# Reordering of norm and square-sum work on the scalar and vector engines in the software-pipelined mix phase

A Trainium2 kernel in raw Bass, reviewed for correctness before it was run.

## The reference

~~~python
import jax, jax.numpy as jnp
from jax import lax
import numpy as np
D_MODEL = 1024
BATCH = 1
SEQ = 1024
DEPTH = 1
N_MEM = 256
HEAD_DIM = 64
MIX_WIDTH = D_MODEL
NSA_HEADS = (MIX_WIDTH // 2) // HEAD_DIM
NSA_KV_GROUPS = 2
NSA_HPG = NSA_HEADS // NSA_KV_GROUPS
NSA_WIDTH = NSA_HEADS * HEAD_DIM
NSA_KV_WIDTH = NSA_KV_GROUPS * HEAD_DIM
CMP_BLOCK = 32
CMP_STRIDE = 16
CMP_HIDDEN = 2 * HEAD_DIM
SEL_BLOCK = 64
SEL_TOPK = 8
WINDOW = 512
Q_BLOCK = 128
RET_HEADS = (MIX_WIDTH - NSA_WIDTH) // HEAD_DIM
RET_WIDTH = RET_HEADS * HEAD_DIM
RET_CHUNK = 128
ROPE_BASE = 10000.0
PROJ_WIDTH = NSA_WIDTH + 6 * NSA_KV_WIDTH + 3 * NSA_HEADS + 4 * RET_WIDTH
PROJ_SPLIT_POINTS = (NSA_WIDTH, NSA_WIDTH + 6 * NSA_KV_WIDTH,
                     NSA_WIDTH + 6 * NSA_KV_WIDTH + 3 * NSA_HEADS)
MEM_HEADS = 4
MEM_WIDTH = MEM_HEADS * HEAD_DIM
N_GROUPS = 4
EXPERTS_PER_GROUP = 8
N_EXPERTS = N_GROUPS * EXPERTS_PER_GROUP
TOP_K_IN_GROUP = 2
EXPERT_FF = D_MODEL // 4
MOE_BLOCK = 128
EPS = 1e-6
NEG_INF = -1e30
FORCE_SCORE = 1e9
kernel_name = 'hymba_nsa_retention_hmoe_layer'
def rms_norm(x, g):
    xf = x.astype(jnp.float32)
    y = xf * lax.rsqrt(jnp.mean(xf * xf, axis=-1, keepdims=True) + EPS)
    return (y * g.astype(jnp.float32)).astype(x.dtype)
def masked_softmax(s, mask):
    s = jnp.where(mask, s.astype(jnp.float32), NEG_INF)
    m = jnp.max(s, axis=-1, keepdims=True)
    p = jnp.exp(s - m) * mask
    return p / jnp.maximum(jnp.sum(p, axis=-1, keepdims=True), 1e-30)
def compress_blocks(kv, pos, w1, w2):
    B, S, G, Dh = kv.shape
    n_c = (S - CMP_BLOCK) // CMP_STRIDE + 1
    idx = np.arange(n_c)[:, None] * CMP_STRIDE + np.arange(CMP_BLOCK)[None, :]
    blk = kv[:, idx] + pos[None, None, :, None, :]
    blk = jnp.moveaxis(blk, 3, 2).reshape(B, n_c, G, CMP_BLOCK * Dh)
    return jax.nn.silu(blk @ w1) @ w2
def sel_from_cmp_matrix(n_c, n_sel):
    c0 = np.arange(n_c) * CMP_STRIDE
    s0 = np.arange(n_sel) * SEL_BLOCK
    ov = np.minimum(c0[None, :] + CMP_BLOCK, s0[:, None] + SEL_BLOCK) - np.maximum(c0[None, :], s0[:, None])
    return (np.clip(ov, 0, None) / CMP_BLOCK).astype(np.float32)
def nsa_mixer(q, kc, vc, ks, vs, kw, vw, gates, q_norm, kc_norm, ks_norm, kw_norm,
              pos_k, pos_v, ck_w1, ck_w2, cv_w1, cv_w2):
    B, S = q.shape[:2]
    G, R, Dh = NSA_KV_GROUPS, NSA_HPG, HEAD_DIM
    q = rms_norm(q.reshape(B, S, G, R, Dh), q_norm) * (Dh ** -0.5)
    t_pos = jnp.arange(S)
    kcmp = rms_norm(compress_blocks(kc, pos_k, ck_w1, ck_w2), kc_norm)
    vcmp = compress_blocks(vc, pos_v, cv_w1, cv_w2)
    n_c = kcmp.shape[1]
    c_end = jnp.arange(n_c) * CMP_STRIDE + CMP_BLOCK - 1
    cmask = c_end[None, :] <= t_pos[:, None]
    s_c = jnp.einsum('bsgrd,bcgd->bsgrc', q, kcmp)
    p_c = masked_softmax(s_c, cmask[None, :, None, None, :])
    o_cmp = jnp.einsum('bsgrc,bcgd->bsgrd', p_c.astype(vcmp.dtype), vcmp)
    n_sel = S // SEL_BLOCK
    m_sc = jnp.asarray(sel_from_cmp_matrix(n_c, n_sel))
    imp = jnp.einsum('bsgrc,jc->bsgj', p_c, m_sc)
    blk_id = jnp.arange(n_sel)[None, :]
    cur = (t_pos // SEL_BLOCK)[:, None]
    forced = (blk_id == 0) | (blk_id == cur) | (blk_id == cur - 1)
    future = blk_id > cur
    imp = jnp.where(forced[None, :, None, :], FORCE_SCORE,
                    jnp.where(future[None, :, None, :], NEG_INF, imp))
    k_top = min(SEL_TOPK, n_sel)
    _, sel_idx = lax.top_k(imp, k_top)
    ks = rms_norm(ks, ks_norm)
    kw = rms_norm(kw, kw_norm)
    k_blocks = ks.reshape(B, n_sel, SEL_BLOCK, G, Dh).transpose(0, 3, 1, 2, 4)
    v_blocks = vs.reshape(B, n_sel, SEL_BLOCK, G, Dh).transpose(0, 3, 1, 2, 4)
    kw_pad = jnp.pad(kw, ((0, 0), (WINDOW, 0), (0, 0), (0, 0)))
    vw_pad = jnp.pad(vw, ((0, 0), (WINDOW, 0), (0, 0), (0, 0)))
    nq = S // Q_BLOCK
    q_blocks = q.reshape(B, nq, Q_BLOCK, G, R, Dh).transpose(1, 0, 2, 3, 4, 5)
    idx_blocks = sel_idx.reshape(B, nq, Q_BLOCK, G, k_top).transpose(1, 0, 3, 2, 4)
    gather = jax.vmap(jax.vmap(lambda kb, ib: kb[ib]))
    def block_attn(args):
        i, qb, ib = args
        t = i * Q_BLOCK + jnp.arange(Q_BLOCK)
        ksel = gather(k_blocks, ib).reshape(B, G, Q_BLOCK, k_top * SEL_BLOCK, Dh)
        vsel = gather(v_blocks, ib).reshape(B, G, Q_BLOCK, k_top * SEL_BLOCK, Dh)
        kpos = (ib[..., None] * SEL_BLOCK + jnp.arange(SEL_BLOCK)).reshape(B, G, Q_BLOCK, k_top * SEL_BLOCK)
        smask = (kpos <= t[None, None, :, None]).transpose(0, 2, 1, 3)[:, :, :, None, :]
        s_s = jnp.einsum('bqgrd,bgqkd->bqgrk', qb, ksel)
        p_s = masked_softmax(s_s, smask)
        o_s = jnp.einsum('bqgrk,bgqkd->bqgrd', p_s.astype(vsel.dtype), vsel)
        kwin = lax.dynamic_slice_in_dim(kw_pad, i * Q_BLOCK, Q_BLOCK + WINDOW, axis=1)
        vwin = lax.dynamic_slice_in_dim(vw_pad, i * Q_BLOCK, Q_BLOCK + WINDOW, axis=1)
        wpos = i * Q_BLOCK - WINDOW + jnp.arange(Q_BLOCK + WINDOW)
        diff = t[:, None] - wpos[None, :]
        wmask = (wpos[None, :] >= 0) & (diff >= 0) & (diff < WINDOW)
        s_w = jnp.einsum('bqgrd,bkgd->bqgrk', qb, kwin)
        p_w = masked_softmax(s_w, wmask[None, :, None, None, :])
        o_w = jnp.einsum('bqgrk,bkgd->bqgrd', p_w.astype(vwin.dtype), vwin)
        return o_s, o_w
    o_sel, o_win = lax.map(block_attn, (jnp.arange(nq), q_blocks, idx_blocks))
    o_sel = o_sel.transpose(1, 0, 2, 3, 4, 5).reshape(B, S, G, R, Dh)
    o_win = o_win.transpose(1, 0, 2, 3, 4, 5).reshape(B, S, G, R, Dh)
    g = jax.nn.sigmoid(gates.astype(jnp.float32)).reshape(B, S, G, R, 3).astype(o_cmp.dtype)
    out = g[..., 0:1] * o_cmp + g[..., 1:2] * o_sel + g[..., 2:3] * o_win
    return out.reshape(B, S, NSA_HEADS, Dh)
def rotary(x, pos):
    half = x.shape[-1] // 2
    inv_freq = ROPE_BASE ** (-jnp.arange(half, dtype=jnp.float32) / half)
    ang = pos.astype(jnp.float32)[:, None] * inv_freq[None, :]
    cos, sin = jnp.cos(ang)[None, :, None, :], jnp.sin(ang)[None, :, None, :]
    x1, x2 = x[..., :half], x[..., half:]
    return jnp.concatenate([x1 * cos - x2 * sin, x1 * sin + x2 * cos], axis=-1)
def retention_mixer(q, k, v, g, out_norm):
    B, S = q.shape[:2]
    H, Dh, C = RET_HEADS, HEAD_DIM, RET_CHUNK
    f32 = jnp.float32
    pos = jnp.arange(S)
    q = rotary(q.reshape(B, S, H, Dh).astype(f32), pos)
    k = rotary(k.reshape(B, S, H, Dh).astype(f32), pos) * (Dh ** -0.5)
    v = v.reshape(B, S, H, Dh).astype(f32)
    log_gamma = jnp.log1p(-jnp.power(2.0, -5.0 - jnp.arange(H, dtype=f32)))
    n_ch = S // C
    i = jnp.arange(C, dtype=f32)
    rel = i[:, None] - i[None, :]
    decay = jnp.where(rel >= 0, jnp.exp(jnp.maximum(rel, 0.0)[None] * log_gamma[:, None, None]), 0.0)
    qc = q.reshape(B, n_ch, C, H, Dh)
    kc = k.reshape(B, n_ch, C, H, Dh)
    vc = v.reshape(B, n_ch, C, H, Dh)
    inner = jnp.einsum('bnihd,bnjhd->bnhij', qc, kc) * decay[None, None]
    o_inner = jnp.einsum('bnhij,bnjhd->bnihd', inner, vc)
    xi = jnp.exp((i + 1.0)[:, None] * log_gamma[None, :])
    zeta = jnp.exp((C - 1.0 - i)[:, None] * log_gamma[None, :])
    gamma_c = jnp.exp(C * log_gamma)
    def step(state, xs):
        qn, kn, vn = xs
        cross = jnp.einsum('bihd,bhde->bihe', qn, state) * xi[None, :, :, None]
        state = gamma_c[None, :, None, None] * state + jnp.einsum('bjhd,bjhe->bhde', kn * zeta[None, :, :, None], vn)
        return state, cross
    state0 = jnp.zeros((B, H, Dh, Dh), f32)
    _, o_cross = lax.scan(step, state0, (qc.transpose(1, 0, 2, 3, 4), kc.transpose(1, 0, 2, 3, 4), vc.transpose(1, 0, 2, 3, 4)))
    y = (o_inner + o_cross.transpose(1, 0, 2, 3, 4)).reshape(B, S, H, Dh)
    mu = jnp.mean(y, axis=-1, keepdims=True)
    var = jnp.mean(jnp.square(y - mu), axis=-1, keepdims=True)
    y = (y - mu) * lax.rsqrt(var + EPS) * out_norm.astype(f32).reshape(H, Dh)
    return (jax.nn.silu(g.astype(f32)).reshape(B, S, H, Dh) * y).astype(g.dtype)
def memory_cross_attention(x, mem, norm_x, norm_mem, wq, wkv, q_norm, k_norm, wo):
    B, S, _ = x.shape
    M = mem.shape[1]
    h = rms_norm(x, norm_x)
    hm = rms_norm(mem, norm_mem)
    q = rms_norm((h @ wq).reshape(B, S, MEM_HEADS, HEAD_DIM), q_norm) * (HEAD_DIM ** -0.5)
    k, v = jnp.split(hm @ wkv, 2, axis=-1)
    k = rms_norm(k.reshape(B, M, MEM_HEADS, HEAD_DIM), k_norm)
    v = v.reshape(B, M, MEM_HEADS, HEAD_DIM)
    p = jax.nn.softmax(jnp.einsum('bshd,bmhd->bhsm', q, k).astype(jnp.float32), axis=-1)
    o = jnp.einsum('bhsm,bmhd->bshd', p.astype(v.dtype), v).reshape(B, S, MEM_WIDTH)
    return o @ wo
def hierarchical_moe(x, norm_g, w_rg, b_rg, w_re, b_re, w_gate, w_up, w_down):
    B, S, Dm = x.shape
    T = B * S
    K = TOP_K_IN_GROUP
    h = rms_norm(x, norm_g).reshape(T, Dm)
    g_logits = (h @ w_rg).astype(jnp.float32) + b_rg.astype(jnp.float32)
    g_prob = jax.nn.softmax(g_logits, axis=-1)
    grp = jnp.argmax(g_logits, axis=-1)
    g_w = jnp.take_along_axis(g_prob, grp[:, None], axis=-1)
    e_all = jnp.einsum('td,gde->tge', h, w_re).astype(jnp.float32) + b_re.astype(jnp.float32)
    e_logits = jnp.take_along_axis(e_all, grp[:, None, None], axis=1)[:, 0]
    top_val, top_local = lax.top_k(e_logits, K)
    e_w = jax.nn.softmax(top_val, axis=-1) * g_w
    expert_id = grp[:, None] * EXPERTS_PER_GROUP + top_local
    A = T * K
    flat_e = expert_id.reshape(A)
    flat_tok = jnp.repeat(jnp.arange(T, dtype=jnp.int32), K)
    flat_w = e_w.reshape(A)
    order = jnp.argsort(flat_e)
    se, stok, sw = flat_e[order], flat_tok[order], flat_w[order]
    counts = jnp.bincount(flat_e, length=N_EXPERTS)
    start = jnp.cumsum(counts) - counts
    padded = (counts + MOE_BLOCK - 1) // MOE_BLOCK * MOE_BLOCK
    pend = jnp.cumsum(padded)
    pstart = pend - padded
    dest = pstart[se] + jnp.arange(A) - start[se]
    P = A + N_EXPERTS * MOE_BLOCK
    n_blocks = P // MOE_BLOCK
    row_tok = jnp.full((P,), T, jnp.int32).at[dest].set(stok)
    row_w = jnp.zeros((P,), h.dtype).at[dest].set(sw.astype(h.dtype))
    blk_e = jnp.minimum(jnp.searchsorted(pend, jnp.arange(n_blocks) * MOE_BLOCK, side='right'), N_EXPERTS - 1)
    h_pad = jnp.concatenate([h, jnp.zeros((1, Dm), h.dtype)], axis=0)
    x_rows = h_pad[row_tok].reshape(n_blocks, MOE_BLOCK, Dm)
    def expert_block(args):
        xb, e = args
        return (jax.nn.silu(xb @ w_gate[e]) * (xb @ w_up[e])) @ w_down[e]
    y_rows = lax.map(expert_block, (x_rows, blk_e)).reshape(P, Dm)
    y = jax.ops.segment_sum(y_rows * row_w[:, None], row_tok, num_segments=T + 1)[:T]
    return y.reshape(B, S, Dm)
def setup_inputs(seed: int = 0) -> dict:
    key = jax.random.key(seed)
    keys = iter(jax.random.split(key, 48))
    f32 = jnp.float32
    L, Dh, D = DEPTH, HEAD_DIM, D_MODEL
    def nrm(shape, scale):
        return jax.random.normal(next(keys), shape, f32) * scale
    def gain(shape):
        return 1.0 + nrm(shape, 0.02)
    return {
        'x': nrm((BATCH, SEQ, D), 1.0),
        'mem': nrm((BATCH, N_MEM, D), 1.0),
        'mix_norm': gain((L, D)),
        'w_in': nrm((L, D, PROJ_WIDTH), D ** -0.5),
        'nsa_q_norm': gain((L, Dh)),
        'nsa_kcmp_norm': gain((L, Dh)),
        'nsa_ksel_norm': gain((L, Dh)),
        'nsa_kwin_norm': gain((L, Dh)),
        'cmp_pos_k': nrm((L, CMP_BLOCK, Dh), 0.1),
        'cmp_pos_v': nrm((L, CMP_BLOCK, Dh), 0.1),
        'cmp_k_w1': nrm((L, CMP_BLOCK * Dh, CMP_HIDDEN), (CMP_BLOCK * Dh) ** -0.5),
        'cmp_k_w2': nrm((L, CMP_HIDDEN, Dh), CMP_HIDDEN ** -0.5),
        'cmp_v_w1': nrm((L, CMP_BLOCK * Dh, CMP_HIDDEN), (CMP_BLOCK * Dh) ** -0.5),
        'cmp_v_w2': nrm((L, CMP_HIDDEN, Dh), CMP_HIDDEN ** -0.5),
        'nsa_out_norm': gain((L, NSA_WIDTH)),
        'ret_out_norm': gain((L, RET_WIDTH)),
        'w_out': nrm((L, MIX_WIDTH, D), MIX_WIDTH ** -0.5),
        'mem_x_norm': gain((L, D)),
        'mem_kv_norm': gain((L, D)),
        'mem_wq': nrm((L, D, MEM_WIDTH), D ** -0.5),
        'mem_wkv': nrm((L, D, 2 * MEM_WIDTH), D ** -0.5),
        'mem_q_norm': gain((L, Dh)),
        'mem_k_norm': gain((L, Dh)),
        'mem_wo': nrm((L, MEM_WIDTH, D), MEM_WIDTH ** -0.5),
        'ffn_norm': gain((L, D)),
        'router_group_w': nrm((L, D, N_GROUPS), D ** -0.5),
        'router_group_b': nrm((L, N_GROUPS), 0.01),
        'router_expert_w': nrm((L, N_GROUPS, D, EXPERTS_PER_GROUP), D ** -0.5),
        'router_expert_b': nrm((L, N_GROUPS, EXPERTS_PER_GROUP), 0.01),
        'exp_w_gate': nrm((L, N_EXPERTS, D, EXPERT_FF), D ** -0.5),
        'exp_w_up': nrm((L, N_EXPERTS, D, EXPERT_FF), D ** -0.5),
        'exp_w_down': nrm((L, N_EXPERTS, EXPERT_FF, D), EXPERT_FF ** -0.5),
    }
def reference(x, mem, mix_norm, w_in, nsa_q_norm, nsa_kcmp_norm, nsa_ksel_norm, nsa_kwin_norm,
              cmp_pos_k, cmp_pos_v, cmp_k_w1, cmp_k_w2, cmp_v_w1, cmp_v_w2,
              nsa_out_norm, ret_out_norm, w_out,
              mem_x_norm, mem_kv_norm, mem_wq, mem_wkv, mem_q_norm, mem_k_norm, mem_wo,
              ffn_norm, router_group_w, router_group_b, router_expert_w, router_expert_b,
              exp_w_gate, exp_w_up, exp_w_down):
    B, S, _ = x.shape
    G, Dh = NSA_KV_GROUPS, HEAD_DIM
    for l in range(DEPTH):
        h = rms_norm(x, mix_norm[l])
        proj = h @ w_in[l]
        q_a, kv_a, gate_a, ret_a = jnp.split(proj, list(PROJ_SPLIT_POINTS), axis=-1)
        kc, vc, ks, vs, kw, vw = jnp.split(kv_a.reshape(B, S, 6, G, Dh), 6, axis=2)
        o_a = nsa_mixer(q_a, kc[:, :, 0], vc[:, :, 0], ks[:, :, 0], vs[:, :, 0], kw[:, :, 0], vw[:, :, 0], gate_a,
                        nsa_q_norm[l], nsa_kcmp_norm[l], nsa_ksel_norm[l], nsa_kwin_norm[l],
                        cmp_pos_k[l], cmp_pos_v[l], cmp_k_w1[l], cmp_k_w2[l], cmp_v_w1[l], cmp_v_w2[l])
        o_a = rms_norm(o_a, nsa_out_norm[l].reshape(NSA_HEADS, Dh)).reshape(B, S, NSA_WIDTH)
        q_r, k_r, v_r, g_r = jnp.split(ret_a, 4, axis=-1)
        o_b = retention_mixer(q_r, k_r, v_r, g_r, ret_out_norm[l]).reshape(B, S, RET_WIDTH)
        x = x + jnp.concatenate([o_a, o_b], axis=-1) @ w_out[l]
        x = x + memory_cross_attention(x, mem, mem_x_norm[l], mem_kv_norm[l], mem_wq[l], mem_wkv[l],
                                       mem_q_norm[l], mem_k_norm[l], mem_wo[l])
        x = x + hierarchical_moe(x, ffn_norm[l], router_group_w[l], router_group_b[l],
                                 router_expert_w[l], router_expert_b[l],
                                 exp_w_gate[l], exp_w_up[l], exp_w_down[l])
    return x
_drawn_inputs = setup_inputs
def setup_inputs(seed=0):
    import zlib
    import numpy as np
    out = dict(_drawn_inputs(seed))
    spreads = {}
    factors = {'nsa_q_norm': 3.144,
     'nsa_kcmp_norm': 2.951,
     'nsa_ksel_norm': 5.447,
     'nsa_kwin_norm': 6.598,
     'nsa_out_norm': 3.29,
     'ret_out_norm': 4.91,
     'mem_x_norm': 8.0,
     'mem_kv_norm': 8.0,
     'mem_q_norm': 8.0,
     'mem_k_norm': 8.0,
     'router_group_b': 64.0,
     'router_expert_b': 39.224,
     'ffn_norm': 8.0}
    for name, (base, spread) in spreads.items():
        noise = np.random.default_rng([zlib.crc32(name.encode()), seed]).standard_normal(out[name].shape)
        drawn = base * np.exp(spread * noise) if base else spread * noise
        out[name] = __import__('jax').numpy.asarray(drawn.astype(out[name].dtype))
    for name, factor in factors.items():
        out[name] = (out[name] * factor).astype(out[name].dtype)
    return out
~~~

## The kernel before

This version passed the check below.

Parts that the change does not touch are left out, as marked.

~~~python
from contextlib import ExitStack
import numpy as np
import concourse.bass as bass
from concourse import mybir
F32 = mybir.dt.float32
F32R = mybir.dt.float32r
BF16 = mybir.dt.bfloat16
I32 = mybir.dt.int32
ALU = mybir.AluOpType
ACT = mybir.ActivationFunctionType
AX = mybir.AxisListType
P = 128
D = 1024
S = 1024
KT = D // P
NT = S // P
HD = 64
NH = 8
NG = 2
HPG = NH // NG
PROJ = 3352
NMEM = 256
MH = 4
NC = 64
NCR = 63
CB = 32
CS = 16
NSEL = 16
NE = 32
EG = 8
FF = 256
MAXI = 48
SLOTS = 4
RING = 6
ROWS_RING = 5
AHEAD = 5
STEPS = 3
ROUNDS = NE // SLOTS - 1
BASE = 4 + STEPS * ROUNDS
TURNS_MAX = ROUNDS + MAXI - BASE
NONE = 1 << 20
MASKED = -1e30
TAKEN = -3e38
EPS = 1e-6
CHUNKS = [(1304, 512), (1816, 512), (2328, 512), (0, 512), (512, 512), (1024, 280), (2840, 512)]
RQ, RK, RV, Q, KV1, KV2, RG = range(7)
W_ORDER = (RV, Q, KV1, KV2, RG, RQ, RK)
# ... lines 48 to 53 left out
EARLY, NEARLY = pack([("ident", 128), ("tri", 128), ("gammac", 512)])
MIDDLE, NMIDDLE = pack([("causal", 128), ("window", 128), ("cbias", 512), ("cmask", 64), ("impa", 128), ("impb", 128),
                        ("selm", 16), ("esel", 1024)])
LATE, NLATE = pack([("before", 128), ("ones", 128), ("iota", 128), ("thr", 16), ("tie", 32), ("free", 32), ("first", 32), ("left", 32), ("nth", 32), ("sevens", 3), ("settle", 2 * TURNS_MAX), ("pref8", 8),
# ... lines 58 to 68 left out
def phase_semaphores(nc, m):
    def take(name):
        m.taken.append(nc.alloc_semaphore(name=name))
# ... lines 72 to 80 left out
def phase_project(nc, m, io):
    with ExitStack() as st:
        sem = phase_semaphores(nc, m)
        sb = lambda n, s, d=F32: st.enter_context(nc.sbuf_tensor(n, s, d))
        ps = lambda n: st.enter_context(nc.psum_tensor(n, [P, 512], F32))
# ... lines 86 to 124 left out
        NCH = 20
# ... lines 126 to 474 left out
def phase_keys(nc, m, io):
    T = 2
    with ExitStack() as st:
        sem = phase_semaphores(nc, m)
        sb = lambda n, s, d=F32: st.enter_context(nc.sbuf_tensor(n, s, d))
        ps = lambda n: st.enter_context(nc.psum_tensor(n, [P, 512], F32))
# ... lines 481 to 686 left out
GATEUP = KT * 2 * FF
RUN = 1024
# ... lines 689 to 705 left out
def phase_select(nc, m, io):
    with ExitStack() as st:
        sem = phase_semaphores(nc, m)
        sb = lambda n, s, d=F32: st.enter_context(nc.sbuf_tensor(n, s, d))
        ps = lambda n: st.enter_context(nc.psum_tensor(n, [P, 512], F32))
# ... lines 711 to 874 left out
def phase_attend(nc, m, io):
    units = list(attention_units())
    before = list(m.taken)
    with ExitStack() as st:
        sem = phase_semaphores(nc, m)
        sb = lambda n, s, d=F32: st.enter_context(nc.sbuf_tensor(n, s, d))
# ... lines 881 to 891 left out
        sc = [st.enter_context(nc.psum_tensor(f"asc{b}", [P, S], F32)) for b in range(2)]
        tp = [st.enter_context(nc.psum_tensor(f"atp{b}", [P, 512], F32)) for b in range(2)]
        ov = [st.enter_context(nc.psum_tensor(f"aov{b}", [P, 512], F32)) for b in range(2)]
# ... lines 895 to 903 left out
        U = len(units)
        PER = 2 * NH
        with nc.Block() as block:
# ... lines 907 to 1033 left out
            def _(dve):
# ... lines 1035 to 1052 left out
                STEPS = 6
                def finish(i, step):
                    b = i % 2
                    g3 = m.gate[:, i * 24:(i + 1) * 24].rearrange("p (h c) -> p c h", c=3)
                    if step == 1:
                        dve.wait_ge(s["read"], 2 * i + 2)
                        done(nc.vector.tensor_tensor(t1[:], t1[:], t2[:], ALU.add))
                        done(nc.vector.tensor_copy(w[b][:, 16:24], g3[:, 0, :]))
                    elif step == 2:
                        dve.wait_ge(oc_in[b], 16 * (i // 2 + 1))
                        done(nc.vector.tensor_tensor(heads(t2[:]), heads(ocmp[b][:]),
                                                     bc(w[b][:, 16:24].unsqueeze(2), [P, NH, HD]), ALU.mult))
                        done(nc.vector.tensor_tensor(t1[:], t1[:], t2[:], ALU.add))
                    elif step == 3:
                        done(nc.vector.tensor_tensor(t2[:], t1[:], t1[:], ALU.mult))
                    elif step == 4:
                        done(nc.vector.tensor_reduce(stat[:], heads(t2[:]), AX.X, ALU.add))
                        nc.vector.tensor_scalar(stat[:], stat[:], 1.0 / HD, EPS, ALU.mult,
                                                ALU.add).then_inc(s["ms"], 1)
                    elif step == 5:
                        dve.wait_ge(s["rs"], i + 1)
                        done(nc.vector.tensor_tensor(heads(t1[:]), heads(t1[:]), bc(pw[:].unsqueeze(2), [P, NH, HD]),
# ... lines 1075 to 1083 left out
                for u in range(U + 5):
# ... lines 1085 to 1089 left out
                    if i >= 1 and since == 0:
                        gates(i - 1)
                    elif i >= 1 and since <= STEPS:
                        finish(i - 1, since)
AGE = dict(A=0, B=2, C=3, D=4, E=5, F=6)
ORDER = "EFDCBA"
TURNS = dict(A=2, B=2, C=1, D=2, E=1, F=2)
def phase_mix(nc, m, io, out):
# ... lines 1098 to 1103 left out
    with ExitStack() as st:
        sem = phase_semaphores(nc, m)
        sb = lambda n, s, d=F32: st.enter_context(nc.sbuf_tensor(n, s, d))
        others = sb("x1", [P, NT - 1, D])
        x1 = lambda t: others[:, t - 1, :] if t else m.first[:, 1, :]
        ps = lambda n, w=512: st.enter_context(nc.psum_tensor(n, [P, w], F32))
# ... lines 1110 to 1136 left out
        with nc.Block() as block:
# ... lines 1138 to 1149 left out
                sp.dma_start(m.late[:], io["late"]).then_inc(s["late_in"], 16)
                sp.wait_ge(s["o7"], 1)
                sp.dma_start(ocv[NT - 1, :, 0:512], out7).then_inc(s["o7out"], 16)
                for step in range(1, len(steps)):
                    if step == NT - 1:
                        sp.wait_ge(s["o7out"], 16)
                    if 1 < step < NT:
                        load(step)
                    t = step - AGE["E"]
                    if 0 <= t < NT:
                        sp.wait_ge(s["h3"], t + 1)
                        sp.dma_start(hv[t], h3[:]).then_inc(s["h3out"], 16)
                        sp.wait_ge(s["x2"], 2 * t + 2)
                        sp.dma_start(av[t], x1(t)).then_inc(s["kept"], 16)
                    if step == NT - 1 + AGE["E"]:
                        sp.wait_ge(s["mmA"], 2 * NT)
                        load_expert(sp, m, io, 2 * EG, 2)
                        sp.wait_ge(s["mmE"], 2 * NT)
                        load_expert(sp, m, io, 3 * EG, 3)
                sp.wait_ge(s["h3out"], 16 * NT)
                sp.wait_ge(s["kept"], 16 * NT)
                sp.wait_ge(s["late_in"], 16)
            @block.tensor
            def _(pe):
                def turn(X, t):
                    f = use[X, t]
                    src = dict(A=lambda k: o[t % 2][:, k * P:(k + 1) * P], B=lambda k: h1[t % 2][:, k * P:(k + 1) * P],
                               C=lambda k: qn[:, k * P:(k + 1) * P],
                               D=lambda k: pr[:].rearrange("p h c -> p (h c)")[:, k * P:(k + 1) * P],
                               E=lambda k: om[:, k * P:(k + 1) * P], F=lambda k: h3[:, k * P:(k + 1) * P])[X]
                    if X == "A":
                        pe.wait_ge(*loaded(t))
                    else:
                        ready, n = dict(B=(s["h1"], 1), C=(s["qn"], 1), D=(s["expd"], MH), E=(s["om"], 1), F=(s["h3"], 1))[X]
                        pe.wait_ge(ready, n * (t + 1))
                    for j in range(TURNS[X]):
                        if f + j >= 2:
                            pe.wait_ge(s["evac"], f + j - 1)
                        for k in range(4 if TURNS[X] == 2 else 2):
                            last = nc.tensor.transpose(tp[(f + j) % 2][:, k * P:(k + 1) * P], src(4 * j + k),
                                                       m.c("ident"))
                        last.then_inc(s["turned"], 1)
                def dense(X, t, out, w, n, kt):
                    for k in range(kt):
                        last = nc.tensor.matmul(out, turned_to[X][:, k, :], w(k), start=k == 0, stop=k == kt - 1)
                    last.then_inc(finished[X], 1)
                finished = dict(A=s["mmA"], B=s["mmB"], C=s["mmC"], D=s["mmD"], E=s["mmE"], F=s["mmF"])
                def product(X, t):
                    pe.wait_ge(s["evac"], use[X, t] + TURNS[X])
                    if X in "AE":
                        first, second = (t, max(0, t - AGE["E"] + 1)) if X == "A" else (min(NT, t + AGE["E"]), t)
                        w, kt = (m.w_out, KT) if X == "A" else (m.wo, 2)
                        for half in range(2):
                            if first:
                                pe.wait_ge(s["x1"], 2 * first - 1 + half)
                            if second:
                                pe.wait_ge(s["x2"], 2 * second - 1 + half)
                            dense(X, t, pj[half][:], lambda k: w[:, k, 512 * half:512 * half + 512], 512, kt)
                    elif X == "B":
                        f_before = max(0, t + AGE["B"] - AGE["F"] + 1)
                        if t:
                            pe.wait_ge(s["qraw"], t)
                        if f_before:
                            pe.wait_ge(s["lg"], min(NT, f_before))
                        dense(X, t, qb[:, 0:256], lambda k: m.wq[:, k, :], 256, KT)
                    elif X == "F":
                        pe.wait_ge(s["w_in"], 64)
                        b_before = min(NT, t + AGE["F"] - AGE["B"])
                        pe.wait_ge(s["qraw"], b_before)
                        if t:
                            pe.wait_ge(s["lg"], t)
                        dense(X, t, qb[:, 0:36], lambda k: wr[:, k, :], 36, KT)
                    elif X == "C":
                        if t:
                            pe.wait_ge(s["expd"], MH * t)
                        for a in range(2):
                            last = nc.tensor.matmul(sc[:, a * 512:(a + 1) * 512], turned_to[X][:, a, :],
                                                    m.kmT[:, a].rearrange("p a c -> p (a c)"), start=True, stop=True)
                        last.then_inc(s["mmC"], 1)
                    elif X == "D":
                        if t:
                            pe.wait_ge(s["om"], t)
                        for h in range(MH):
                            for k in range(2):
                                last = nc.tensor.matmul(ov[:, h * HD:(h + 1) * HD], turned_to[X][:, 2 * h + k, :],
                                                        m.vm[:, k, h * HD:(h + 1) * HD], start=k == 0, stop=k == 1)
                        last.then_inc(s["mmD"], 1)
                pe.wait_ge(m.w_out_in, 48)
                for step in steps:
                    for k, (X, t) in enumerate(step):
                        turn(X, t)
                        if k:
                            product(*step[k - 1])
                    product(*step[-1])
                keep_warm(nc, m, sc[:, 0:512], 6)
            @block.scalar
            def _(act):
                counts = dict(A=(s["mmA"], 2), B=(s["mmB"], 1), C=(s["mmC"], 1), D=(s["mmD"], 1), E=(s["mmE"], 2), F=(s["mmF"], 1))
                def evac(X, t):
                    f = use[X, t]
                    if t:
                        sm, n = counts[X]
                        act.wait_ge(sm, n * t)
                    for j in range(TURNS[X]):
                        act.wait_ge(s["turned"], f + j + 1)
                        k = 4 if TURNS[X] == 2 else 2
                        nc.scalar.activation(turned_to[X][:, 4 * j:4 * j + k, :],
                                             tp[(f + j) % 2][:, 0:k * P].rearrange("p (k q) -> p k q", k=k), ACT.Copy,
                                             scale=m.mqgain[:] if X == "C" else 1.0).then_inc(s["evac"], 1)
                def work(X, t):
                    if X == "A":
                        act.wait_ge(s["x1"], 2 * t + 2)
                        nc.scalar.activation(junk[:], x1(t), ACT.Square, accum_out=ssA[:]).then_inc(s["sqA"], 1)
                    elif X == "E":
                        act.wait_ge(s["x2"], 2 * t + 2)
                        nc.scalar.activation(junk[:], x1(t), ACT.Square, accum_out=ssE[:]).then_inc(s["sqE"], 1)
                    elif X == "B":
                        act.wait_ge(s["mmB"], t + 1)
                        nc.scalar.activation(qraw[:], qb[:, 0:256], ACT.Copy).then_inc(s["qraw"], 1)
                    elif X == "C":
                        act.wait_ge(s["nmax"], t + 1)
                        for h in range(MH):
                            nc.scalar.activation(pr[:, h, :], sc[:, h * NMEM:(h + 1) * NMEM], ACT.Exp,
                                                 bias=nm[:, h:h + 1], accum_out=den[:, h:h + 1]).then_inc(s["expd"], 1)
                def squares_A(st):
                    if 0 <= st - 1 < NT:
                        work("A", st - 1)
                for st, step in enumerate(steps):
                    todo = dict(step)
                    if st < AGE["B"]:
                        evac("A", st)
                        squares_A(st)
                        continue
                    for X in "EFDC":
                        if X == "D":
                            squares_A(st)
                        if X in todo:
                            evac(X, todo[X])
                    if "E" in todo:
                        work("E", todo["E"])
                    for X in "BA":
                        if X in todo:
                            evac(X, todo[X])
                    for X in "CB":
                        if X in todo:
                            work(X, todo[X])
            @block.gpsimd
            def _(pool):
                pool.wait_ge(s["ms7"], 1)
                nc.gpsimd.tensor_tensor(m.lastpw[:], m.laststat[:], m.mhalf[:, 0:8], ALU.pow).then_inc(s["rs7"], 1)
                for st, step in enumerate(steps):
                    for X, t in sorted(step + [("A", st - 1)] * (0 <= st - 1 < NT), key=lambda job: "EABFDC".index(job[0])):
                        if X in "BE" or X == "A" and t == st - 1:
                            ms, rs, a, b, n = dict(A=(s["msA"], s["rsA"], msA, rsA, 1), B=(s["msB"], s["rsB"], stq, pwq, 4),
                                                   E=(s["msE"], s["rsE"], msE, rsE, 1))[X]
                            pool.wait_ge(ms, t + 1)
                            nc.gpsimd.tensor_tensor(b[:], a[:], m.mhalf[:, 0:n], ALU.pow).then_inc(rs, 1)
            @block.vector
            def _(dve):
                done = Chain(dve, s["chain"])
                def residual(t, mm, mark):
                    for half in range(2):
                        c = slice(512 * half, 512 * half + 512)
                        dve.wait_ge(mm, 2 * t + half + 1)
                        nc.vector.tensor_tensor(x1(t)[:, c], x1(t)[:, c], pj[half][:], ALU.add).then_inc(mark, 1)
                        dve.wait_ge(mark, 2 * t + half + 1)
                def hottest(src, mx, n, k, out):
                    done(nc.vector.tensor_reduce(mx, src, AX.X, ALU.max))
                    done(nc.vector.scalar_tensor_tensor(k, src, mx, m.c("pref8")[:, 0:n], ALU.is_equal, ALU.mult))
                    done(nc.vector.tensor_reduce(km[:], k, AX.X, ALU.max))
                    done(nc.vector.tensor_scalar(out, k, km[:], None, ALU.is_equal))
                def choose(t):
                    dve.wait_ge(s["lg"], t + 1)
                    if t == 0:
                        dve.wait_ge(s["late_in"], 16)
                    G, E = m.lg[:, t, 0:4], m.lg[:, t, 4:36].rearrange("p (g e) -> p e g", g=4)
                    hottest(G, m.gmax[:, t:t + 1], 4, key[:, 0:4], m.ghot[:, t, :])
                    done(nc.vector.tensor_tensor(big[:].rearrange("p (g e) -> p e g", g=4), E,
                                                 bc(m.ghot[:, t, :].unsqueeze(1), [P, EG, 4]), ALU.mult))
                    done(nc.vector.tensor_reduce(e8[:], big[:].rearrange("p (g e) -> p e g", g=4), AX.X, ALU.add))
                    hottest(e8[:], m.top[:, 0, t:t + 1], EG, key[:], m.ehot[:, 0, t, :])
                    done(nc.vector.scalar_tensor_tensor(e8[:], m.ehot[:, 0, t, :], TAKEN, e8[:], ALU.mult, ALU.add))
                    hottest(e8[:], m.top[:, 1, t:t + 1], EG, key[:], m.ehot[:, 1, t, :])
                def work(X, t):
                    if X == "A":
                        dve.wait_ge(*loaded(t))
                        residual(t, s["mmA"], s["x1"])
                    elif X == "H":
                        dve.wait_ge(s["sqA"], t + 1)
                        nc.vector.tensor_scalar(msA[:], ssA[:], 1.0 / D, EPS, ALU.mult, ALU.add).then_inc(s["msA"], 1)
                        dve.wait_ge(s["w_in"], 64)
                        dve.wait_ge(s["rsA"], t + 1)
                        if t >= 2:
                            dve.wait_ge(s["turned"], use["B", t - 2] + 2)
                        nc.vector.scalar_tensor_tensor(h1[t % 2], x1(t), rsA[:], gx[:], ALU.mult,
                                                       ALU.mult).then_inc(s["h1"], 1)
                    elif X == "B":
                        dve.wait_ge(s["qraw"], t + 1)
                        done(nc.vector.tensor_tensor(q2[:], qraw[:], qraw[:], ALU.mult))
                        done(nc.vector.tensor_reduce(stq[:], heads(q2[:], MH), AX.X, ALU.add))
                        nc.vector.tensor_scalar(stq[:], stq[:], 1.0 / HD, EPS, ALU.mult, ALU.add).then_inc(s["msB"], 1)
                        dve.wait_ge(s["rsB"], t + 1)
                        if t:
                            dve.wait_ge(s["turned"], use["C", t - 1] + 1)
                        nc.vector.tensor_tensor(heads(qn[:], MH), heads(qraw[:], MH),
                                                bc(pwq[:].unsqueeze(2), [P, MH, HD]), ALU.mult).then_inc(s["qn"], 1)
                    elif X == "C":
                        dve.wait_ge(s["mmC"], t + 1)
                        if t:
                            dve.wait_ge(s["expd"], MH * t)
                        nc.vector.tensor_reduce(nm[:], heads(sc[:], MH), AX.X, ALU.max, negate=True
                                ).then_inc(s["nmax"], 1)
                    elif X == "D":
                        dve.wait_ge(s["mmD"], t + 1)
                        if t:
                            dve.wait_ge(s["turned"], use["E", t - 1] + 1)
                        nc.vector.tensor_tensor(heads(om[:], MH), heads(ov[:, 0:256], MH),
                                                bc(rden[:].unsqueeze(2), [P, MH, HD]), ALU.mult).then_inc(s["om"], 1)
                    elif X == "E":
                        residual(t, s["mmE"], s["x2"])
                        dve.wait_ge(s["sqE"], t + 1)
                        nc.vector.tensor_scalar(msE[:], ssE[:], 1.0 / D, EPS, ALU.mult, ALU.add).then_inc(s["msE"], 1)
                        dve.wait_ge(s["w_in"], 64)
                        dve.wait_ge(s["rsE"], t + 1)
                        if t:
                            dve.wait_ge(s["turned"], use["F", t - 1] + 2)
                            dve.wait_ge(s["h3out"], 16 * t)
                        v = lambda a: a.rearrange("p (q k) -> p q k", k=KT)
                        nc.vector.scalar_tensor_tensor(h3[:].rearrange("p (k q) -> p q k", k=KT), v(x1(t)),
                                                       rsE[:], v(gf[:]), ALU.mult, ALU.mult).then_inc(s["h3"], 1)
                    elif X == "F":
                        dve.wait_ge(s["mmF"], t + 1)
                        nc.vector.tensor_tensor(m.lg[:, t, :], qb[:, 0:36], br[:], ALU.add).then_inc(s["lg"], 1)
                done(nc.vector.tensor_tensor(t2, t1, t1, ALU.mult))
                done(nc.vector.tensor_reduce(m.laststat[:], heads(t2), AX.X, ALU.add))
                nc.vector.tensor_scalar(m.laststat[:], m.laststat[:], 1.0 / HD, EPS, ALU.mult, ALU.add).then_inc(s["ms7"], 1)
                dve.wait_ge(s["rs7"], 1)
                done(nc.vector.tensor_tensor(heads(t1), heads(t1), bc(m.lastpw[:].unsqueeze(2), [P, NH, HD]), ALU.mult))
                nc.vector.tensor_tensor(out7, t1, m.gout, ALU.mult).then_inc(s["o7"], 1)
                for st, step in enumerate(steps):
                    for X, t in step:
                        if X == "D":
                            dve.wait_ge(s["expd"], MH * (t + 1))
                            done(nc.vector.reciprocal(rden[:], den[:]))
                    todo = dict(step)
                    for X in "EHFDCB":
                        if X == "H":
                            if 0 <= st - 1 < NT:
                                work("H", st - 1)
                        elif X in todo:
                            work(X, todo[X])
                    if "F" in todo:
                        choose(todo["F"])
                    if "A" in todo:
                        work("A", todo["A"])
def phase_route(nc, m, io):
    with ExitStack() as st:
        sem = phase_semaphores(nc, m)
        sb = lambda n, s, d=F32: st.enter_context(nc.sbuf_tensor(n, s, d))
        ps = lambda n, w=512: st.enter_context(nc.psum_tensor(n, [P, w], F32))
        gs, d = m.gexp, m.dexp
        hot = m.spare[:, NE * NE:NE * NE + 2 * NT * NE].rearrange("p (k t e) -> p k t e", k=2, t=NT)
        both = sb("rboth", [P, NT, NE])
        place = sb("rplace", [P, NT, NE])
        prod = m.spare[:, NE * NE + 2 * NT * NE:].rearrange("p (k t e) -> p k t e", k=2, t=NT)
        cnt, key, rank, item_of, cap, here, more, over, ovst, ones, lane = [
            sb("r" + n, [P, NE]) for n in "cnt key rank itemof cap here more over ovst one lane".split()]
        low, col, blank = sb("rlow", [P, 4]), sb("rcol", [P, 1]), sb("rblank", [P, 1])
        diag, less, named = [m.spare[0:NE, k * NE:(k + 1) * NE] for k in range(3)]
        eboth = sb("reboth", [P, NT, EG])
        cmp_ = sb("rcmp", [P, NE, 7])
        at, item, row = [sb("rt" + n, [P, 2, NT]) for n in "at item row".split()]
        rhot, hits = m.rhot, m.hits
        tok = sb("rtok", [P, MAXI])
        ihot = sb("rih", [P, 2 * NT, 2, MAXI], BF16)
        small = sb("rsmall", [P, 64])
        pp, tot, rm, spare = ps("rpp"), ps("rtot"), ps("rrm"), ps("rspare")
        s = {n: sem("r_" + n) for n in "gs d both counted placed rhot hit blank ihot mapped keyed ranked laned picked named chain".split()}
        PART = NT // 2
        flat = lambda t: t[:].rearrange("p k t -> p (k t)")
        with nc.Block() as block:
            @block.sync
            def _(sp):
                sp.wait_ge(s["named"], 1)
                for n in range(SLOTS, RING):
                    e = sp.value_load(m.experts[0:1, n:n + 1], min_val=0, max_val=NE - 1)
                    load_gateup(sp, m, io, e, n)
                    if n < RING - 1:
                        load_down(sp, m, io, e, n)
            @block.gpsimd
            def _(pool):
                nc.gpsimd.memset(blank[:], 0.0).then_inc(s["blank"], 1)
            @block.scalar
            def _(act):
                act.wait_ge(s["blank"], 1)
                for rows_ in m.xg + m.y:
                    nc.scalar.activation(rows_[:], bc(blank[:], [P, D]), ACT.Copy)
                act.wait_ge(s["gs"], 1)
                nc.scalar.activation(gs[:], gs[:], ACT.Exp)
                act.wait_ge(s["d"], 1)
                nc.scalar.activation(d[:], d[:], ACT.Exp)
            @block.tensor
            def _(pe):
                pe.wait_ge(s["both"], 1)
                rows = both[:].rearrange("p t e -> p (t e)")
                nc.tensor.matmul(tot[:, 0:256], m.c("ones"), rows, start=True, stop=True).then_inc(s["counted"], 1)
                nc.tensor.matmul(pp[:, 0:256], m.c("before"), rows, start=True, stop=False)
                for t in range(NT - 1):
                    last = nc.tensor.matmul(pp[:, NE * (t + 1):256], m.c("ones"),
                                            bc(both[:, t, :].unsqueeze(1), [P, NT - 1 - t, NE]),
                                            start=False, stop=t == NT - 2)
                last.then_inc(s["placed"], 1)
                pe.wait_ge(s["keyed"], 1)
                nc.tensor.matmul(tot[:, 256:256 + NE], m.c("ones")[0:NE, :], less, start=True,
                                 stop=True).then_inc(s["ranked"], 1)
                keep_warm(nc, m, spare[:], 3)
                pe.wait_ge(s["laned"], 1)
                nc.tensor.matmul(tot[:, 256 + NE:256 + 2 * NE], m.c("ones")[0:NE, :], named, start=True,
                                 stop=True).then_inc(s["picked"], 1)
                keep_warm(nc, m, spare[:], 7)
                pe.wait_ge(s["ihot"], 2)
                for n in range(2 * NT):
                    pe.wait_ge(s["rhot"], n // PART + 1)
                    last = nc.tensor.matmul(rm[:, 0:2 * MAXI], rhot[:, n, :], ihot[:, n].rearrange("p a i -> p (a i)"),
                                            start=n == 0, stop=n == 2 * NT - 1)
                last.then_inc(s["mapped"], 1)
                keep_warm(nc, m, spare[:], 2)
            @block.vector
            def _(dve):
                done = Chain(dve, s["chain"])
                tt, ts, red = nc.vector.tensor_tensor, nc.vector.tensor_scalar, nc.vector.tensor_reduce
                by_hot = lambda t, e: tt(t.rearrange("p t (g e) -> p t g e", g=4),
                                         bc(m.ghot[:].unsqueeze(3), [P, NT, 4, EG]),
                                         bc(e.unsqueeze(2), [P, NT, 4, EG]), ALU.mult)
                done(tt(eboth[:], m.ehot[:, 0], m.ehot[:, 1], ALU.add))
                by_hot(both[:], eboth[:]).then_inc(s["both"], 1)
                for k in range(2):
                    done(by_hot(hot[:, k], m.ehot[:, k]))
                tt(gs[:], m.lg[:, :, 0:4], bc(m.gmax[:].unsqueeze(2), [P, NT, 4]), ALU.subtract).then_inc(s["gs"], 1)
                tt(d[:], m.top[:, 1], m.top[:, 0], ALU.subtract).then_inc(s["d"], 1)
                done(nc.vector.memset(ones[:], 1.0))
                stt = nc.vector.scalar_tensor_tensor
                v, nth, second, side, ovend = m.pair, m.nth, m.second, m.side, m.ovend
                dve.wait_ge(s["counted"], 1)
                done(red(cnt[:], tot[:, 0:256].rearrange("p (t e) -> p e t", t=NT), AX.X, ALU.add))
                done(stt(key[:], cnt[:], float(NE), m.c("tie"), ALU.mult, ALU.add))
                by_group = key[:].rearrange("p (g e) -> p g e", g=4)
                done(red(low[:], by_group, AX.X, ALU.min))
                done(tt(rank[:].rearrange("p (g e) -> p g e", g=4), by_group, bc(low[:].unsqueeze(2), [P, 4, EG]),
                        ALU.is_equal))
                done(stt(key[:], rank[:], -1e5, key[:], ALU.mult, ALU.add))
                def own(row):
                    done(tt(diag, row[0:NE, :], m.c("ident")[0:NE, 0:NE], ALU.mult))
                    done(red(col[0:NE, :], diag, AX.X, ALU.add))
                own(key)
                ts(less, key[0:NE, :], col[0:NE, :], None, ALU.is_lt).then_inc(s["keyed"], 1)
                dve.wait_ge(s["ranked"], 1)
                done(ts(v[:], tot[:, 256:256 + NE], 17.5, None, ALU.is_gt))
                pairs = m.pairs
                done(nc.vector.tensor_tensor_scan(pairs[:], ones[:], v[:], 0.0, ALU.mult, ALU.add))
                done(tt(nth[:], v[:], m.c("left"), ALU.mult))
                done(tt(nth[:], nth[:], pairs[:], ALU.subtract))
                done(tt(nth[:], nth[:], m.c("nth"), ALU.add))
                done(ts(second[:], nth[:], 6.5, None, ALU.is_gt))
                done(ts(side[:], second[:], -2.0, 1.0, ALU.mult, ALU.add))
                done(tt(side[:], side[:], v[:], ALU.mult))
                done(stt(item_of[:], nth[:], float(STEPS), side[:], ALU.mult, ALU.add))
                done(stt(item_of[:], second[:], -19.0, item_of[:], ALU.mult, ALU.add))
                done(tt(item_of[:], item_of[:], m.c("free"), ALU.mult))
                done(tt(item_of[:], item_of[:], m.c("first"), ALU.add))
                done(stt(lane[:], nth[:], float(SLOTS), m.side[:], ALU.mult, ALU.add))
                done(stt(lane[:], m.second[:], -25.0, lane[:], ALU.mult, ALU.add))
                done(tt(lane[:], lane[:], m.c("free"), ALU.mult))
                done(tt(lane[:], lane[:], m.c("first"), ALU.add))
                own(lane)
                ts(named, m.c("item")[0:NE, 0:NE], col[0:NE, :], m.c("place")[0:NE, :], ALU.is_equal,
                   ALU.mult).then_inc(s["laned"], 1)
                done(ts(cap[:], v[:], -64.0, float(P), ALU.mult, ALU.add))
                done(tt(here[:], v[:], side[:], ALU.subtract))
                done(stt(here[:], item_of[:], 4.0, here[:], ALU.mult, ALU.add))
                done(ts(here[:], here[:], 32.0, None, ALU.mult))
                done(stt(more[:], v[:], 64.0, cnt[:], ALU.mult, ALU.add))
                thr = m.c("thr")[:, 1:8]
                done(tt(cmp_[:], bc(more[:].unsqueeze(2), [P, NE, 7]), bc(thr.unsqueeze(1), [P, NE, 7]), ALU.is_gt))
# ... lines 1534 to 1577 left out
def phase_experts(nc, m, io, out):
    with ExitStack() as st:
        sem = phase_semaphores(nc, m)
        sb = lambda n, s, d=F32: st.enter_context(nc.sbuf_tensor(n, s, d))
        ps = lambda n, w=512: st.enter_context(nc.psum_tensor(n, [P, w], F32))
# ... lines 1583 to 1610 left out
        FIXED = 4 + STEPS * AHEAD
        FIRST = 4 + SLOTS * AHEAD
# ... lines 1613 to 1650 left out
        with nc.Block() as block:
# ... lines 1652 to 1682 left out
            def _(pool):
# ... lines 1684 to 1699 left out
                def bring(b, j, other=None):
                    n, k = nth(b, j), buf(b, j)
                    if b is not None:
                        pool.wait_ge(kept[k], 16 * (b + used(0, j) - 1))
                    elif j >= STEPS:
                        pool.wait_ge(kept[k], 16 * (used(b, j) - 1))
                    if other is not None:
# ... lines 1707 to 1766 left out
            def _(pe):
# ... lines 1768 to 1812 left out
                def body(b, j):
# ... lines 1814 to 1817 left out
                    if b is None and j:
                        down(None, j - 1, j - 1)
                    elif b is not None and j:
                        down(b, j - 1, nth(b, j - 1))
                    elif b is not None:
                        down(b - 1, 2, nth(b, 0) - 1)
                    turn_h(b, j)
# ... lines 1825 to 1844 left out
            def _(dve):
                copy = lambda o, a: nc.vector.tensor_copy(o, a)
                tt, ts, red = nc.vector.tensor_tensor, nc.vector.tensor_scalar, nc.vector.tensor_reduce
                def body(b, j):
# ... lines 1849 to 1852 left out
                    if b is None and j == 0:
                        row_weights()
                    elif b is None:
                        add_y(buf(None, j - 1), used(None, j - 1), j - 1)
                    elif j:
                        add_y(j - 1, used(b, j - 1), nth(b, j - 1))
                    else:
# ... lines 1860 to 1926 left out
def build(nc, io, out):
    with ExitStack() as st:
        sb = lambda n, s, d=F32: st.enter_context(nc.sbuf_tensor(n, s, d))
        sem = lambda n: st.enter_context(nc.semaphore(n))
        m = Memory()
        dram = lambda n, s: nc.dram_tensor(n, s, F32, kind="Internal").ap()
# ... lines 1933 to 1960 left out
        W = KT * 2 * FF + 2 * D
# ... lines 1962 to 1971 left out
        with ExitStack() as st2:
            ab = lambda n, s, d=F32: st2.enter_context(nc.sbuf_tensor(n, s, d))
# ... lines 1974 to 2076 left out
def kernel(**inputs):
# ... lines 2078 to 2110 left out
    io = {n: nc.dram_tensor("in_" + n, v.shape, mybir.dt.from_np(v.dtype), kind="ExternalInput").ap()
                            for n, v in arrays.items()}
    out = nc.dram_tensor("out_0", (1, S, D), F32, kind="ExternalOutput").ap()
# ... lines 2114 to 2117 left out
~~~

## The change

The mix phase runs six pipelined jobs (A to F) per token tile across PE, ScalarE, VectorE, Pool and SP. The change takes the round trips for norm statistics off the critical path. ScalarE now evacuates all transposes of a step before it squares the A result. VectorE splits job E into the residual add (E) and the norm (G), and runs F before G and D and C before H, so that it has work to do while ScalarE and Pool produce the sums and powers.

~~~diff
--- before.py
+++ after.py
@@ -1280,17 +1280,16 @@
                         evac("A", st)
                         squares_A(st)
                         continue
                     for X in "EFDC":
-                        if X == "D":
-                            squares_A(st)
                         if X in todo:
                             evac(X, todo[X])
                     if "E" in todo:
                         work("E", todo["E"])
                     for X in "BA":
                         if X in todo:
                             evac(X, todo[X])
+                    squares_A(st)
                     for X in "CB":
                         if X in todo:
                             work(X, todo[X])
             @block.gpsimd
@@ -1366,8 +1365,9 @@
                         nc.vector.tensor_tensor(heads(om[:], MH), heads(ov[:, 0:256], MH),
                                                 bc(rden[:].unsqueeze(2), [P, MH, HD]), ALU.mult).then_inc(s["om"], 1)
                     elif X == "E":
                         residual(t, s["mmE"], s["x2"])
+                    elif X == "G":
                         dve.wait_ge(s["sqE"], t + 1)
                         nc.vector.tensor_scalar(msE[:], ssE[:], 1.0 / D, EPS, ALU.mult, ALU.add).then_inc(s["msE"], 1)
                         dve.wait_ge(s["w_in"], 64)
                         dve.wait_ge(s["rsE"], t + 1)
@@ -1391,12 +1391,15 @@
                         if X == "D":
                             dve.wait_ge(s["expd"], MH * (t + 1))
                             done(nc.vector.reciprocal(rden[:], den[:]))
                     todo = dict(step)
-                    for X in "EHFDCB":
+                    for X in "EFGDCHB":
                         if X == "H":
                             if 0 <= st - 1 < NT:
                                 work("H", st - 1)
+                        elif X == "G":
+                            if "E" in todo:
+                                work("G", todo["E"])
                         elif X in todo:
                             work(X, todo[X])
                     if "F" in todo:
                         choose(todo["F"])
~~~

## The check

The check is the build for the chip, then a run in the instruction-level simulator with its race detector on. The run must end, and the outputs must be finite and agree with the reference within bounds. The ways it can end:

A. it passes
B. a data race: two accesses to the same memory (SBUF, PSUM or DRAM) that nothing orders, a PSUM bank conflict among them
C. a semaphore race: a wait that different increments can meet, or an increment or clear that is not ordered with a wait and can change what the wait sees
D. deadlock or hang: instructions wait on each other for ever, whether the build finds the cycle, the simulator stops, or the run times out
E. NaN or inf turns up in an output or on the way
F. wrong values: finite, but they differ from the reference by more than the check allows
G. a read of memory that was never written or still holds another tile's data, or an access out of bounds
H. the build refuses the kernel: no space, an operand or instruction that the hardware rules do not allow, or a check of the builder such as low-precision accumulation
I. the chip stops the program with an error

## The review, before the run

Notation: at step st the jobs are E(st-5), F(st-6), D(st-4), C(st-3), B(st-2), A(st), plus the deferred norm H(st-1). The arithmetic is unchanged and only program order on two engines moves, so the main risks are a wait cycle or a lost ordering.

**Wait cycle inside a step (least trusted).**
- PE order is turn E, turn F, product E, turn D, product F, turn C, product D, turn B, product C, turn A, product B, product A.
- ScalarE order is now evac E F D C, square E, evac B A, square A, exp C, copy B.
- VectorE order is now reciprocal, E, F, G, D, C, H, B, choose, A.

Each VectorE wait in turn:
- E needs `mmE`, which needs evac E and `x1` and `x2` of earlier steps.
- F needs `mmF`. Product F waits on `qraw >= st-2` and `lg >= t`, both from step st-1.
- G needs `sqE`. Square E follows evac C and needs `x2`, which E has already raised. `turned` at `use["F", t-1] + 2` is turn F of this same step, second on PE. `h3out >= 16*t` is SP's previous step.
- D needs `mmD`, and C needs `mmC`. Neither product waits on VectorE work of this step directly; turn B waits on evac C at most.
- H needs `sqA`, now behind evac A(st). That needs turn A, which needs `loaded(st)` and evac B. Evac B sits behind square E, which needs only E's residual. Nothing there needs H(st): turn B(st-2) uses `h1` from H(st-2), done at step st-1.
- B needs `qraw`, hence `mmB`. Product B waits on `lg >= st-5`, which is F of this step, now earlier on VectorE.
- A needs `mmA`, hence `x2 >= 2*(st-4)-1+half`, which is this step's E.

ScalarE's exp C waits on `nmax`, raised before H, so square A ahead of it closes no loop. The body of `load` is not shown, but turn A, and through it `mmB` and VectorE's B, already depended on `loaded(st)` before the change.

**Pool order.** Pool takes E, A(st-1), B by the key `"EABFDC"`. VectorE raises `msE` in G, `msA` in H and `msB` in B, the same order.

**Edges.** Steps 0 and 1 keep the early branch. At st=8, `squares_A(8)` still runs for t=7 without an A job, and H(7) and Pool's A(7) run too. At st=12, G(7) runs because E is in `todo`. Each of `sqA`, `sqE`, `msA`, `msE`, `h1` and `h3` still gets eight increments.

**Buffers.**
- `x1(t)`: G reads after both residual halves, each followed by `dve.wait_ge(mark, ...)`. The late square A read completes before H, and the next write is E four steps later.
- `ssA`, `ssE`: the next square waits on `x1` or `x2`, raised after H or G read the sum and waited for `rsA` or `rsE`. Safe.
- `h1`, `h3`: the reuse waits on `turned` and `h3out` moved with the writes. Safe.
- `junk`: square E now precedes square A in a step. Both are ScalarE writes, and the pair was equally unfenced in the opposite order in the passing version.
- `qraw`: copy B(t) follows PE's wait on `qn` in turn C(t-1), after the last VectorE read. Unchanged.
- `den`, `nm`, `pr`: reciprocal is still first in the step, and `nmax` and `expd` still fence them.
- `gx`, `gf`, `br`: H at step 1 has waited `w_in` 64 before F first reads `br` at step 6.

**PSUM.** `qb` alternates through `lg` and `qraw`, `pj` through `x1` and `x2`, `sc` through `nmax` and `expd`, and `ov` through `om`. All these waits are intact. `tp` is evacuated in the order PE fills it.

**Tail.** SP's expert loads at step 12 follow `h3 >= 8`, which now comes after F(6) as well, so ordering is only tightened.

**Semaphores.** Each changed semaphore has one incrementing engine. No new shapes or operands appear, so the builder has nothing new to refuse.

Remaining doubt: hidden aliases among buffers declared in omitted lines, and `load`'s waits.

Chances: A 91%, B 3%, C 1%, D 3%, E 0.5%, F 0.5%, G 0.5%, H 0.3%, I 0.2%.
Forecast: A.

## The result

The version failed with a data race.

~~~text
RaceCondition: Single-core race (core 0)
WRITE(xjunk) without proper synchronization with prior op WRITE(xjunk) which is Activation instruction #556, but this WRITE is only synchronized with Activation instructions through #555.
Prior Instruction I-8140 : ACT Activation wait:S[x_x2]>=8 out=[dt.bfloat16@xjunk_set:[[1024, 128], [1, 1024]], dt.float32@xssE_set:[[1, 128], [1, 1]]] in=[dt.float32@x1_set+2048:[[7168, 128], [1, 1024]], 0, 1, 0] func=ActivationFunctionType.Square  update:S[x_sqE]++1
Current Instruction I-8147 : ACT Activation wait:S[x_x1]>=16 out=[dt.bfloat16@xjunk_set:[[1024, 128], [1, 1024]], dt.float32@xssA_set:[[1, 128], [1, 1]]] in=[dt.float32@x1_set+6144:[[7168, 128], [1, 1024]], 0, 1, 0] func=ActivationFunctionType.Square  update:S[x_sqA]++1
~~~

## The repair

A later version passed the same check. Against the failing version:

~~~diff
--- before.py
+++ after.py
@@ -1253,21 +1253,24 @@
                     for j in range(TURNS[X]):
                         act.wait_ge(s["turned"], f + j + 1)
                         k = 4 if TURNS[X] == 2 else 2
                         nc.scalar.activation(turned_to[X][:, 4 * j:4 * j + k, :],
                                              tp[(f + j) % 2][:, 0:k * P].rearrange("p (k q) -> p k q", k=k), ACT.Copy,
                                              scale=m.mqgain[:] if X == "C" else 1.0).then_inc(s["evac"], 1)
                 def work(X, t):
                     if X == "A":
                         act.wait_ge(s["x1"], 2 * t + 2)
+                        if t + 2 > AGE["E"]:
+                            act.wait_ge(s["sqE"], t + 2 - AGE["E"])
                         nc.scalar.activation(junk[:], x1(t), ACT.Square, accum_out=ssA[:]).then_inc(s["sqA"], 1)
                     elif X == "E":
                         act.wait_ge(s["x2"], 2 * t + 2)
+                        act.wait_ge(s["sqA"], min(NT, t + AGE["E"] - 1))
                         nc.scalar.activation(junk[:], x1(t), ACT.Square, accum_out=ssE[:]).then_inc(s["sqE"], 1)
                     elif X == "B":
                         act.wait_ge(s["mmB"], t + 1)
                         nc.scalar.activation(qraw[:], qb[:, 0:256], ACT.Copy).then_inc(s["qraw"], 1)
                     elif X == "C":
                         act.wait_ge(s["nmax"], t + 1)
                         for h in range(MH):
                             nc.scalar.activation(pr[:, h, :], sc[:, h * NMEM:(h + 1) * NMEM], ACT.Exp,
                                                  bias=nm[:, h:h + 1], accum_out=den[:, h:h + 1]).then_inc(s["expd"], 1)
~~~

## Which parts matter

Each of these was run through the same check:

- only the part of the repair at lines 1262 to 1262 (from `nc.scalar.activation(junk[:], x1(t), ACT.Square, accum_out=ssA[:]).the`) of the failing version: passed the check
- only the part of the repair at lines 1265 to 1265 (from `nc.scalar.activation(junk[:], x1(t), ACT.Square, accum_out=ssE[:]).the`) of the failing version: failed with a data race, as before

## Why

**The fault.** Both squares on ScalarE write the same scratch tile: `nc.scalar.activation(junk[:], x1(t), ACT.Square, accum_out=ssE[:])` and the same line with `ssA`. The change moved `squares_A(st)` from before evac D to after evac A. No wait names this write-after-write pair, so its order had always come from other handshakes. The move took it out of their reach in one step.

**Which trip.** The prior write waits `S[x_x2]>=8`. With `2 * t + 2` that is t = 3, and job E with age 5 puts it at st = 8. The current write waits `S[x_x1]>=16`, so t = 7, which `squares_A` runs at `st - 1`, again st = 8. The offsets 2048 and 6144 agree with `others[:, t - 1, :]`.

**What ScalarE knows there.** Its new order at st = 8 is evac E, F, D, C, square E(3), the two halves of evac B(6), square A(7). There is no A job at st = 8, since t would be 8.
- `x1 >= 16` was raised by VectorE at st = 7. By then VectorE had waited only for square E(2), in G(2).
- Evac B waits for `turned` from turn B. Turn B's second half waits `s["evac"], f + j - 1`, which is `evac >= f`. That covers everything up to evac C, the one activation just before square E.

So knowledge ends one instruction short of square E. This matches "only synchronized with Activation instructions through #555" against #556. It assumes that `use` counts turns in the order `EFDCBA`; that definition is in the omitted lines.

**Why steps 5 to 7 are ordered.** There turn A(st) waits for evac B, which follows square E. Evac A waits for turn A, and square A comes after evac A. Square E is therefore known to be finished.

**Why the earlier version passed.** Square A came first, then evac D, evac C and square E. Turn C waits for D's first evacuation, which is issued after square A. Evac C waits for turn C. D and C both exist at steps 5 to 8, the only steps that hold both squares.

**The repair.** In the A branch, `act.wait_ge(s["sqE"], t + 2 - AGE["E"])` gives 7 + 2 - 5 = 4 for t = 7, so square E(3) has completed. The guard `if t + 2 > AGE["E"]` skips steps before any square E. Alone, this part passed. It is a cure: the wait is on the completion increment of the earlier writer itself.

The added `act.wait_ge(s["sqA"], min(NT, t + AGE["E"] - 1))` in the E branch has nothing to do with this failure; alone it failed as before. It orders square E after the previous step's square A. That was already implied, because H waits `sqA` before VectorE reaches the next step's E, which raises the `x2` that square E waits for.

**Not settled.** The VectorE half of the change was not run by itself. By the trace it plays no part in this race. A separate scratch tile for each square would also remove the shared write; not run.

## On a chip

Probably only the checker objects: in the code shown nothing reads `junk`, and the sums go to separate `ssA` and `ssE`, so overlapping writes would spoil only scratch bytes. The Trainium skill's page "PSUM — Partial Sum Buffer" also calls the ScalarE queue strict FIFO. No chip run is shown, and the declaration of `junk` is in lines left out.

## The review in hindsight

The step that went wrong is: "`junk`: square E now precedes square A in a step. Both are ScalarE writes, and the pair was equally unfenced in the opposite order in the passing version." That the old pair was unfenced was assumed, not traced. It was fenced: evac D and evac C lay between the squares, and turn C waits for an evacuation issued after square A.

The passing version therefore did not show that the checker tolerates unordered writes by one engine to one tile. Its two squares were not such a pair.

The review also had the deciding edge in hand: "At st=8, `squares_A(8)` still runs for t=7 without an A job". It counted semaphore increments there and did not ask what evac A had been ordering. Asking at st = 8 which wait between the two `junk` writes depends on something after square E gives the answer. Evac B reaches back only to evac C, and `x1` only to square E(2).

The tracing of wait cycles, the PSUM handshakes and the increment counts agrees with the runs. The 3 percent on B was far too low for a pair that the review itself described as unfenced.

## What to carry to other kernels

When instructions of one engine are reordered, recheck every pair that writes the same tile, write-only scratch included: this race detector did not accept program order on ScalarE as an order between two writes. Find the wait that proves the first write complete, and do it separately for the first and last steps of a pipeline, where a job that carried the handshake in passing is absent. An earlier version that passed may mean only that the old order was fenced, not that no fence is needed. Where the fence is incidental, wait on the first writer's own completion semaphore.
